# A change to a kernel

A Trainium2 kernel in raw Bass. Each change is traced through the code before it is run; then its result is given, and at the end why.

## The inputs

From the reference program:

~~~python
D_MODEL = 1024
BATCH = 1
SEQ = 1024
DEPTH = 2
HEAD_DIM = 64
BRANCH_WIDTH = D_MODEL
A_Q_HEADS = BRANCH_WIDTH // HEAD_DIM
A_KV_HEADS = 2
A_WINDOW = 128
B_Q_HEADS = BRANCH_WIDTH // HEAD_DIM
B_KV_HEADS = 4
B_PAIRS = ((128, 1), (512, 4), (2048, 16))
N_GROUPS = len(B_PAIRS)
BLOCK = 128
ROT_DIM = HEAD_DIM // 4
ROPE_THETA = 500000.0
EPS = 1e-6
N_MIXERS = 2
N_A = (DEPTH + 1) // 2
N_B = DEPTH // 2
A_COLS = (A_Q_HEADS + 2 * A_KV_HEADS) * HEAD_DIM + BRANCH_WIDTH
B_GROUP_COLS = (B_Q_HEADS + 2 * B_KV_HEADS) * HEAD_DIM
B_COLS = N_GROUPS * B_GROUP_COLS + BRANCH_WIDTH
SCALE = HEAD_DIM ** -0.5
GRID_W = 64
CTX_LEN = 256
N_HEADS = 8
KV_HEADS = 2
GROUP = N_HEADS // KV_HEADS
HEAD_DIM_2 = D_MODEL // N_HEADS
Q_DIM = N_HEADS * HEAD_DIM_2
KV_DIM = KV_HEADS * HEAD_DIM_2
AXIS_DIM = HEAD_DIM_2 // 2
AXIS_PAIRS = AXIS_DIM // 2
ROPE_THETA_2 = 10000.0
Q_BLOCK = 128
ATTN_SCALE = 1.0 / math.sqrt(HEAD_DIM_2)
POOL_WINDOWS = (2, 4, 8, 16)
D_FF = 2816
CONV_W = 3
def setup_inputs(seed=0):
    out = dict(first_inputs(seed))
    for name, value in second_inputs(seed + 1).items():
        if name != "x":
            out[name + "_2"] = value
    return out
def setup_inputs(seed=0):
    import zlib
    import numpy as np
    out = dict(_drawn_inputs(seed))
    spreads = {}
    factors = {'norm_a': 8.0,
     'q_gain_a': 8.0,
     'k_gain_a': 8.0,
     'sinks_a': 8.0,
     'norm_b': 8.0,
     'q_gain_b': 8.0,
     'k_gain_b': 8.0,
     'g_pre_mix_2': 30.28,
     'g_post_ffn_2': 23.6,
     'g_q_2': 64.0,
     'g_k_2': 64.0,
     'b_pool_2': 200.0,
     'pool_scale_2': 200.0,
     'conv_b_2': 200.0,
     'c_2': 2.736,
     'ctx_2': 8.0,
     'c_ctx_2': 8.0,
     'b_mod_2': 8.0,
     'g_post_mix_2': 50.023,
     'g_pre_ffn_2': 8.0,
     'w_qkv_2': 8.0,
     'w_o_2': 8.0,
     'w_pool_2': 8.0,
     'w_up_2': 2.721,
     'conv_w_2': 2.99,
     'w_down_2': 2.721}
    for name, (base, spread) in spreads.items():
        noise = np.random.default_rng([zlib.crc32(name.encode()), seed]).standard_normal(out[name].shape)
        drawn = base * np.exp(spread * noise) if base else spread * noise
        out[name] = __import__('jax').numpy.asarray(drawn.astype(out[name].dtype))
    for name, factor in factors.items():
        out[name] = (out[name] * factor).astype(out[name].dtype)
    return out
~~~

## The kernel

This version passes the check below. Parts that the changes do not touch are left out, as marked.

~~~python
from contextlib import ExitStack
import numpy as np
import concourse.bass as bass
from concourse import mybir
F32 = mybir.dt.float32
F32R = mybir.dt.float32r
ALU = mybir.AluOpType
ACT = mybir.ActivationFunctionType
AX_X = mybir.AxisListType.X
P = 128
D = 1024
KT = D // P
TILES = 8
EPS = 1e-6
HD = 64
# ... lines 16 to 29 left out
class Count:
    made = []
    def __init__(self, nc, ctx, name):
        self.sem, self.base = ctx.enter_context(nc.semaphore(name)), 0
        Count.made.append(self)
    def at(self, n):
        return self.base + n
    def passed(self, n):
        self.base += n
class Core:
# ... lines 40 to 111 left out
        self.x_new = Count(nc, ctx, "x_new")
# ... lines 113 to 137 left out
        self.n_turned = Count(nc, ctx, "n_turned")
        self.n_columns = Count(nc, ctx, "n_columns")
        self.n_high = Count(nc, ctx, "n_high")
        self.n_low = Count(nc, ctx, "n_low")
        self.n_columns_dve = Count(nc, ctx, "n_columns_dve")
        self.combined = Count(nc, ctx, "combined")
        self.combined_high = Count(nc, ctx, "combined_high")
        self.combined_low = Count(nc, ctx, "combined_low")
        self.combined_low_dve = Count(nc, ctx, "combined_low_dve")
# ... lines 147 to 176 left out
        for c, base in zip(Count.made, mark):
            c.base = base
    def sb(self, stack, name, shape, dt=F32):
        self.n += 1
        return stack.enter_context(self.nc.sbuf_tensor(f"{name}_{self.n}", shape, dt))
def bcast(ap, n):
    return ap.unsqueeze(2).broadcast_to([ap.shape[0], ap.shape[1], n])
class Weights:
    RING = 4
    HALVES = 2
    def __init__(self, core, st, w, chunk0=0, at=None):
        self.core, self.w, self.chunk0, self.cw = core, w, chunk0, w.shape[3]
# ... lines 189 to 203 left out
        core, KH = self.core, KT // self.HALVES
# ... lines 205 to 211 left out
        pool.nop(nofuse=True)
# ... lines 213 to 218 left out
        core = self.core
        pool.wait_ge(core.raw0.sem, core.raw0.at(16))
        pool.nop(nofuse=True)
# ... lines 222 to 225 left out
        pool.nop(nofuse=True)
        pool.tensor_tensor(lo, raw, hi.bitcast(F32), ALU.subtract).then_inc(core.split.sem, 1)
    def first_splits(self, pool, done=0):
        for k in range(done, self.RING):
            self.split(pool, 0, k)
def project(core, T, tokens_of, mtiles, weights, chunks, dest, add=False, side=None, store=None, silu=False, unsplit=None, old=None):
    nc, (t_hi, t_lo) = core.nc, T
    RING, HALVES = weights.RING, weights.HALVES
# ... lines 234 to 252 left out
    with ExitStack() as st:
        if side:
            side.buffers(st)
        with nc.Block() as block:
# ... lines 257 to 282 left out
            def _(pool):
                def splits(c, first):
                    for k in range(first, KT):
                        if k == RING - 1:
                            pool.wait_ge(core.acc.sem, core.acc.at(c * mtiles + 1))
                        else:
                            done = k + 1 if k < RING - 1 else k
# ... lines 290 to 391 left out
    at = (i % 4) * 2 * P + i // 4
# ... lines 393 to 395 left out
        self.core, self.source = core, source
    def buffers(self, st, tiles):
        core = self.core
# ... lines 399 to 407 left out
        core = self.core
# ... lines 409 to 413 left out
        core, ss, rs = self.core, self.ss[:, s:s + 1], self.rs[:, s:s + 1]
        pool.wait_ge(core.sq.sem, core.sq.at(m + 1))
        pool.nop(nofuse=True)
        pool.wait_ge(core.staged.sem, core.staged.at(m + 1))
        pool.nop(nofuse=True)
        pool.tensor_scalar(rs, ss, 1.0 / D, EPS, ALU.mult, ALU.add).then_inc(core.links_pool.sem, 1)
        pool.wait_ge(core.links_pool.sem, core.links_pool.at(m + 1))
        pool.nop(nofuse=True)
# ... lines 422 to 425 left out
        core = self.core
# ... lines 427 to 431 left out
        core = self.core
# ... lines 433 to 435 left out
def turn(core, tiles, stage, T=None, scale=None, shift=None, plain=None, ahead=None, kept=None):
# ... lines 437 to 550 left out
QUAD = 4
UNITS = QH // QUAD
UCOLS = (QUAD + 2) * HD
UOUT = QUAD * HD + 2 * QUAD
# ... lines 555 to 574 left out
def mixer(core, T, w, groups, masks, columns, weights_at, ahead=None, by_fours=None):
# ... lines 576 to 587 left out
    early = (core.early0, core.early1, core.early2, core.early3)
    gates = (core.gates0, core.gates1)
    with ExitStack() as st:
# ... lines 591 to 606 left out
        U = core.sb(st, "unit_rows", [P, 4, 2, UOUT])
# ... lines 608 to 638 left out
                    def at(stage, t=t, i=i):
                        lag = LAG[stage]
                        if isinstance(i, int) and not 0 <= i - lag < ITEMS:
                            return None
                        group = cur if t >= lag else before
                        if group is None:
                            return None
                        return At(i - lag, (t - lag) % TILES, group, u if t >= lag else u - 1)
# ... lines 647 to 670 left out
        with nc.Block() as block:
# ... lines 672 to 867 left out
            def _(act):
# ... lines 869 to 871 left out
                for k in range(KT):
                    half = (core.raw0, core.raw1)[k // (KT // 2)]
                    act.wait_ge(half.sem, half.at(16))
                    act.activation(w_hi[:, 0, k], raw[:, k], ACT.Copy).then_inc(core.up_hi.sem, 1)
                def step(act, at, t, i, u, more):
                    a = at("turn")
                    if a:
# ... lines 879 to 881 left out
                        act.activation(kT[:, 0, a.par], kbank, ACT.Copy).then_inc(core.kq_hi.sem, 1)
                        for which in range(2):
                            act.activation(q_high(which), q_turned(which), ACT.Copy).then_inc(core.kq_hi.sem, 1)
# ... lines 885 to 899 left out
                    if a:
                        if sinks:
                            act.wait_ge(core.mins.sem, core.mins.at(a.i + 1))
                        for h in range(QUAD):
# ... lines 904 to 907 left out
                            own = U[:, a.q, 0, QUAD * HD + h:QUAD * HD + h + 1]
                            total = U[:, a.q, 0, QUAD * HD + QUAD + h:QUAD * HD + QUAD + h + 1]
                            act.activation(x, x, ACT.Exp, bias=own, scale=-1.0, accum_out=total).then_inc(core.probs.sem, 1)
# ... lines 911 to 913 left out
                    if a:
# ... lines 915 to 918 left out
                        act.activation(dst, src, ACT.Copy).then_inc(core.probs_t_act.sem, 1)
# ... lines 920 to 930 left out
                    if a:
# ... lines 932 to 934 left out
                        act.activation(z[:, a.q], zbank, ACT.Copy).then_inc(core.acc_used_act.sem, 1)
                    a = at("fold")
                    if a and a.g.final:
                        act.wait_ge(core.turned.sem, core.turned.at(a.i - FINAL + 1))
                        act.activation(a.g.columns(columns, a.unit - a.g.first, a.t), y_bank, ACT.Copy).then_inc(core.turned_used.sem, 1)
                walk(act, step)
            @block.vector
            def _(dve):
# ... lines 943 to 956 left out
                def step(dve, at, t, i, u, more):
# ... lines 958 to 965 left out
                    if a:
# ... lines 967 to 982 left out
                        if sinks:
                            own = U[:, a.q, 0, QUAD * HD:QUAD * HD + QUAD]
# ... lines 985 to 987 left out
                            dve.tensor_tensor(own, own, sink, ALU.min).then_inc(core.links_act.sem, 1)
                            dve.wait_ge(core.links_act.sem, core.links_act.at(a.i + 1))
                            dve.tensor_tensor(extra[:, a.q, 0], own, sink, ALU.subtract).then_inc(core.mins.sem, 1)
# ... lines 991 to 1031 left out
                    if a:
                        own, total = U[:, a.q, 0, QUAD * HD:QUAD * HD + QUAD], U[:, a.q, 0, QUAD * HD + QUAD:UOUT]
# ... lines 1034 to 1039 left out
                        if a.g.earlier is not None:
# ... lines 1041 to 1053 left out
                            else:
                                dve.tensor_tensor(total, wsum[:, a.par, 0], wsum[:, a.par, 1], ALU.add)
                                dve.tensor_copy(own, least[:, a.par]).then_inc(core.weighed.sem, 1)
# ... lines 1057 to 1098 left out
def latent_attention(core, q, columns, gain, gain_dram, rotary, kT_hi, kT_lo, v, v_low, ahead):
# ... lines 1100 to 1107 left out
    with ExitStack() as st:
# ... lines 1109 to 1126 left out
        with nc.Block() as block:
# ... lines 1128 to 1286 left out
            def _(act):
                def q_high(act, t, c):
                    act.wait_ge(core.kq_turned.sem, core.kq_turned.at(2 * t + c + 1))
                    act.activation(qT_hi[:, 4 * c:4 * c + 4], q_bank, ACT.Copy).then_inc(core.kq_hi.sem, 1)
# ... lines 1291 to 1299 left out
                def take_factors(p):
                    if not isinstance(p, int) or p > 0:
                        act.wait_ge(core.heads_out.sem, core.heads_out.at(p))
                    act.activation(factors[:], factor_bank, ACT.Copy).then_inc(core.parts_act.sem, 1)
                def tile(act, t, first, more):
                    for h in range(QH2):
                        n = t * QH2 + h
                        some = not (first and h < 2)
                        for g in range(3):
# ... lines 1309 to 1313 left out
                            act.activation(pt(pT_hi, h, g), by_tiles(pt_bank(h % 2, g)), ACT.Copy).then_inc(core.probs_t_act.sem, 1)
# ... lines 1315 to 1322 left out
                act.activation(v_hi[:], v, ACT.Copy).then_inc(core.values_high.sem, 1)
# ... lines 1324 to 1410 left out
RKB = 4 * D
Z_AT, RAW_AT, SUMS_AT, HI0_AT, HI1_AT, LO0_AT = 0, 28 * RKB, 30 * RKB, 63 * RKB // 2, 35 * RKB, 77 * RKB // 2
EARLY = 4
QUARTER = 512
PAIRS = TILES // 2
# ... lines 1416 to 1418 left out
class Combined:
    def __init__(self, core, base):
        self.core = core
        core.n += 1
        self.z = core.nc.alloc_sbuf_tensor_at(f"columns_combined_{core.n}", [P, PAIRS, 2, 7, 4, P], F32R, offset=base + Z_AT)
        self.raw = core.nc.alloc_sbuf_tensor_at(f"up_raw_{core.n}", [P, 4, QUARTER], F32, offset=base + RAW_AT)
    def quarters(self, j, part, a, b):
        return self.z[:, j, part, a:b].rearrange("p q k t -> p (q k t)")
# ... lines 1427 to 1430 left out
def combine(core, dve, own, j):
    b11, b21, b12, b22 = own
    dve.tensor_tensor(b11, b12, b11, ALU.subtract).then_inc(core.combined.sem, 1)
    dve.wait_ge(core.combined.sem, core.combined.at(4 * j + 1))
    dve.tensor_tensor(b12, b22, b12, ALU.subtract).then_inc(core.combined.sem, 1)
    dve.wait_ge(core.combined.sem, core.combined.at(4 * j + 2))
    dve.tensor_tensor(b22, b22, b11, ALU.subtract).then_inc(core.combined.sem, 1)
    dve.wait_ge(core.combined.sem, core.combined.at(4 * j + 3))
    dve.tensor_tensor(b21, b22, b21, ALU.subtract).then_inc(core.combined.sem, 1)
# ... lines 1440 to 1443 left out
class FeedForward:
    ORDER = ((0, 0, 0, True, 1), (5, 6, 1, True, 2), (4, 3, 2, True, 2), (1, 1, 0, False, 1), (2, 5, 1, False, 3),
             (6, 2, 2, False, 2), (3, 4, 3, True, 3))
    def __init__(self, core, combined, base, x_at, y, w_up, w_down, conv, hidden_dram, tail):
        self.core, self.combined, self.y, self.w_up, self.w_down = core, combined, y, w_up, w_down
        self.conv, self.hidden_dram, self.tail = conv, hidden_dram, tail
        core.n += 1
        def place(name, shape, dt, offset):
            return core.nc.alloc_sbuf_tensor_at(f"{name}_{core.n}", shape, dt, offset=offset)
        self.raw = combined.raw
        self.sums = place("up_sums", [P, 3, QUARTER], F32, base + SUMS_AT)
        self.hi = [place("up_high_even", [P, 7, 4, P], F32R, base + HI0_AT), place("up_high_odd", [P, 7, 4, P], F32R, base + HI1_AT)]
        self.lo = [place("up_low_even", [P, 7, 4, P], F32R, base + LO0_AT), place("up_low_odd", [P, 7, 4, P], F32R, x_at + 4 * RKB)]
        self.gate = place("gates", [P, PAIRS, 2, P], F32, x_at)
        self.val = place("values", [P, PAIRS, 2, P], F32, x_at + RKB)
        self.cv = place("hidden", [P, 2, TILES * P], F32, x_at + 2 * RKB)
        self.down_raw = place("down_raw", [P, 2, D], F32, base + RAW_AT)
        self.down_hi = place("down_high", [P, 2, D], F32R, base + RAW_AT + 2 * RKB)
        self.down_lo = place("down_low", [P, 2, D], F32R, base + RAW_AT + 4 * RKB)
        self.h_raw = place("hidden_columns", [P, 2, 512], F32, base + RAW_AT + 6 * RKB)
        self.h_hi = place("hidden_high", [P, 2, 512], F32R, base + LO0_AT)
        self.h_lo = place("hidden_low", [P, 2, 512], F32R, base + LO0_AT + RKB)
# ... lines 1466 to 1483 left out
    def sync(self, sp):
        core, combined, cv, stored, final = self.core, self.combined, self.cv, self.stored, self.final
# ... lines 1486 to 1512 left out
        self.walk(sp, lambda sp, f, s: down(0, f, s))
        for f in range(FT):
            down(1, f, f % 2)
# ... lines 1516 to 1526 stand in the diff
        for n in range(3):
            a, b, src = self.parts(n)
            pool.wait_ge(core.up_hi.sem, core.up_hi.at(3 * f + n + 1))
            pool.nop(nofuse=True)
            pool.tensor_tensor(self.flat(self.lo, s)[:, a * QUARTER:b * QUARTER], src.rearrange("p q n -> p (q n)"),
                               self.flat(self.hi, s)[:, a * QUARTER:b * QUARTER].bitcast(F32), ALU.subtract).then_inc(core.up_lo.sem, 1)
    def gpsimd(self, pool):
        core = self.core
        pool.wait_ge(core.x_kept.sem, core.x_kept.at(0))
        pool.nop(nofuse=True)
        def step(pool, f, s):
            if not self.final(f):
                self.low(pool, f + 1, 1 - s)
        self.walk(pool, step)
        for f in range(FT):
# ... lines 1542 to 1553 stand in the diff
        core = self.core
        if n == 0:
            act.wait_ge(core.raw0.sem, core.raw0.at(16 * f + 16))
# ... lines 1557 to 1559 left out
        act.activation(self.flat(self.hi, s)[:, a * QUARTER:b * QUARTER], src.rearrange("p q n -> p (q n)"), ACT.Copy).then_inc(core.up_hi.sem, 1)
    def scalar(self, act):
        core, gate, val, cv, bank, final, high = self.core, self.gate, self.val, self.cv, self.bank, self.final, self.high
        conv, stored, downs = self.conv, self.stored, self.downs
        def split(h, f, s):
# ... lines 1565 to 1570 left out
            act.activation(self.down_hi[:, s], self.down_raw[:, s], ACT.Copy).then_inc(core.down_hi.sem, 1)
            act.activation(self.h_hi[:, s], self.h_raw[:, s], ACT.Copy).then_inc(core.down_hi.sem, 1)
        def step(act, f, s):
            act.wait_ge(core.products.sem, core.products.at(7 * f + 1))
            need(act, core.gate_used, 2 * f)
            act.activation(pairs(gate, 0), by_pairs(bank(s, 0)), ACT.Copy).then_inc(core.parts_act.sem, 1)
            if not final(f):
                if isinstance(f, int) and f == 0:
                    act.wait_ge(core.combined_low.sem, core.combined_low.at(0))
                    act.wait_ge(core.combined_low_dve.sem, core.combined_low_dve.at(0))
# ... lines 1581 to 1583 left out
            act.activation(pairs(val, 1), by_pairs(bank(s, 2)), ACT.Copy).then_inc(core.parts_act.sem, 1)
# ... lines 1585 to 1589 left out
            act.activation(pairs(gate, 0), by_pairs(bank(s, 0)), ACT.Copy).then_inc(core.parts_act.sem, 1)
# ... lines 1591 to 1606 left out
        for h in range(2):
# ... lines 1608 to 1612 left out
                    core.enter(self.tail.mark)
                    self.tail.scalar_early(act, f)
                    core.enter(self.mark)
# ... lines 1616 to 1625 stand in the diff
        a11, a12, a21, a22 = (self.raw[:, n] for n in range(4))
        s1, s2, s4 = (self.sums[:, n] for n in range(3))
        s3 = a21
# ... lines 1629 to 1637 left out
        core, gate, val, cv, bank, final = self.core, self.gate, self.val, self.cv, self.bank, self.final
# ... lines 1639 to 1693 left out
                dve.tensor_copy(self.y[:, 4 * h + b // 2, 512:D], core.ps[:, b, :]).then_inc(core.acc_used_dve.sem, 1)
    def tensor(self, pe):
        core, nc, hi, lo, combined, final = self.core, self.core.nc, self.hi, self.lo, self.combined, self.final
# ... lines 1697 to 1708 stand in the diff
                elif start:
                    need(pe, core.parts_dve, 5 * f - 10 + (2, 3, 5)[b - 1])
                elif b == 1:
# ... lines 1712 to 1743 left out
        core = self.core
# ... lines 1745 to 1750 left out
class Residual:
    SLOTS = TILES + 8
    def __init__(self, core, base, top, X, kept, factor_row, scale, shift, ahead):
        self.core, self.X, self.kept, self.combined = core, X, kept, ahead.combined
        self.factor_row, self.scale, self.shift, self.ahead = factor_row, scale, shift, ahead
# ... lines 1756 to 1762 stand in the diff
        self.ss = core.stats[:, 0:2 * TILES].rearrange("p (n m) -> p n m", n=2)
        self.rs = core.stats[:, 4 * TILES:6 * TILES].rearrange("p (n m) -> p n m", n=2)
    def tile_at(self, i, lag):
        m = i - lag
        return m if 0 <= m < TILES else None
    def own(self, j):
        t = self.tmp[j % 2]
        return t[:, 0, 0], t[:, 0, 1], t[:, 1, 0], t[:, 1, 1]
    def whole(self, j):
        return self.tmp[j % 2][:].rearrange("p m h n -> p (m h n)")
    def sync(self, sp):
        core = self.core
# ... lines 1775 to 1781 stand in the diff
                sp.wait_ge(core.ready1.sem, core.ready1.at(8 * m + 8))
        for m in range(TILES):
            sp.wait_ge(core.x_new.sem, core.x_new.at(m + 1))
            sp.dma_start(self.kept[:, m], self.X[:, m]).then_inc(core.x_kept.sem, 16)
    def gpsimd(self, pool):
        core, rs = self.core, self.rs
        for i in range(self.SLOTS):
            for n, lag, mean, done in ((0, 0, core.y_mean, core.y_rstd), (1, 2, core.n_mean, core.n_rstd)):
                m = self.tile_at(i, lag)
                if m is not None:
                    pool.wait_ge(mean.sem, mean.at(m + 1))
# ... lines 1793 to 1806 stand in the diff
        done, mean = [core.y_squared, core.n_squared], [core.y_mean, core.n_mean]
        used = []
        def square(n, m, src):
            if used:
                act.wait_ge(*used[-1])
            act.activation(self.junk[:], src, ACT.Square, accum_out=self.ss[:, n, m:m + 1]).then_inc(done[n].sem, 1)
            used.append((done[n].sem, done[n].at(m + 1)))
            act.wait_ge(*used[-1])
            act.activation(self.rs[:, n, m:m + 1], self.ss[:, n, m:m + 1], ACT.Identity, scale=1.0 / D, bias=core.eps[:]).then_inc(mean[n].sem, 1)
        for i in range(self.SLOTS):
            m = self.tile_at(i, 2)
# ... lines 1818 to 1828 stand in the diff
                act.wait_ge(core.n_turned.sem, core.n_turned.at(m + 1))
                if m == 2:
                    act.wait_ge(core.x_new.sem, core.x_new.at(2))
                if j >= 2 and m % 2 == 0:
                    act.wait_ge(core.combined_low.sem, core.combined_low.at(j - 1))
                    act.wait_ge(core.combined_low_dve.sem, core.combined_low_dve.at(j - 1))
                for k in range(4):
                    act.activation(self.own(j)[2 * (m % 2)][:, k * P:(k + 1) * P], ps[:, 2 * (m % 4), k * P:(k + 1) * P], ACT.Identity,
# ... lines 1837 to 1839 left out
                square(0, m, X[:, m])
            m = self.tile_at(i, 5)
            if m is not None:
# ... lines 1843 to 1856 stand in the diff
            m = self.tile_at(i, 3)
            if m is not None:
                dve.wait_ge(core.n_rstd.sem, core.n_rstd.at(m + 1))
# ... lines 1860 to 1874 stand in the diff
                dve.wait_ge(core.n_turned.sem, core.n_turned.at(m + 1))
                if j >= 2 and m % 2 == 0:
                    dve.wait_ge(core.combined_low.sem, core.combined_low.at(j - 1))
                    dve.wait_ge(core.combined_low_dve.sem, core.combined_low_dve.at(j - 1))
                for k in range(4):
                    dve.tensor_scalar(self.own(j)[2 * (m % 2) + 1][:, k * P:(k + 1) * P], ps[:, 2 * (m % 4) + 1, k * P:(k + 1) * P],
                                      self.scale[:, 4 + k:5 + k], self.shift[:, 4 + k:5 + k], ALU.mult, ALU.add).then_inc(core.n_columns_dve.sem, 1)
            m = self.tile_at(i, 1)
            if m is not None:
# ... lines 1884 to 1890 left out
                dve.tensor_tensor(y, y, self.old[:, m], ALU.add).then_inc(core.x_new.sem, 1)
            m = self.tile_at(i, 6)
            if m is not None:
                j = m // 2
                dve.wait_ge(core.n_high.sem, core.n_high.at(m + 1))
                dst, high, src = ((self.combined.quarters(j, 1, 2, 3), self.combined.quarters(j, 0, 2, 3), self.own(j)[3]) if m % 2 else
# ... lines 1897 to 1908 stand in the diff
            pe.wait_ge(core.n_rows.sem, core.n_rows.at(m + 1))
            if m >= 4:
                pe.wait_ge(core.n_columns.sem, core.n_columns.at(4 * (m - 3)))
# ... lines 1912 to 1915 left out
            last.then_inc(core.n_turned.sem, 1)
    def passed(self):
        core, n = self.core, TILES
        for c, each in ((core.y_squared, n), (core.y_mean, n), (core.y_rstd, n), (core.y_scaled, n), (core.x_new, n), (core.n_squared, n),
                        (core.n_mean, n), (core.n_rstd, n), (core.n_rows, n), (core.n_turned, n), (core.n_columns, 4 * n),
                        (core.n_columns_dve, 4 * n), (core.n_high, n), (core.n_low, n), (core.combined, 2 * n), (core.combined_high, PAIRS),
                        (core.combined_low, PAIRS), (core.combined_low_dve, PAIRS), (core.x_kept, 16 * n), (core.post_row, 16), (core.ready0, 8 * n), (core.ready1, 8 * n)):
            c.passed(each)
class Final:
    def __init__(self, core, base, X, kept, factor_row, out):
        self.core, self.X, self.kept, self.factor_row, self.out = core, X, kept, factor_row, out
        at = core.nc.alloc_sbuf_tensor_at
        self.factor = at("final_factor", [P, D], F32, offset=base)
        self.junk = at("final_squares", [P, 2, D], F32, offset=base + RKB)
        self.old = at("final_old_rows", [P, TILES, D], F32, offset=base + 3 * RKB)
        self.ss, self.rs = core.stats[:, 0:TILES], core.stats[:, 4 * TILES:5 * TILES]
    def sync_early(self, sp, f):
        core = self.core
# ... lines 1934 to 1936 left out
        if f < TILES:
            sp.dma_start(self.old[:, f], self.kept[:, f]).then_inc((core.ready0 if f < EARLY else core.ready1).sem, 16)
        if f >= FT - EARLY:
            self.store(sp, f - (FT - EARLY))
    def store(self, sp, m):
        core = self.core
        sp.wait_ge(core.x_new.sem, core.x_new.at(m + 1))
        sp.dma_start(self.out[0, m * P:(m + 1) * P, :], self.X[:, m]).then_inc(core.loads.sem, 16)
    def sync(self, sp):
        core = self.core
# ... lines 1947 to 1950 left out
        core = self.core
# ... lines 1952 to 1967 left out
        core, rs = self.core, self.rs
        pool.wait_ge(core.y_mean.sem, core.y_mean.at(m + 1))
        pool.nop(nofuse=True)
# ... lines 1971 to 1977 left out
    def vector_tile(self, dve, m):
        core, y = self.core, self.X[:, m]
# ... lines 1980 to 1987 left out
        dve.tensor_tensor(y, y, self.old[:, m], ALU.add).then_inc(core.x_new.sem, 1)
# ... lines 1989 to 1996 left out
    def passed(self):
        core, n = self.core, TILES
        for c, each in ((core.y_squared, n), (core.y_mean, n), (core.y_rstd, n), (core.y_scaled, n), (core.x_new, n), (core.post_row, 16),
# ... lines 2000 to 2038 left out
        self.core, self.vectors, self.w, self.chunk0, self.chunks = core, vectors, w, chunk0, chunks
# ... lines 2040 to 2045 left out
        core = self.core
# ... lines 2047 to 2053 left out
        core, nv, links = self.core, self.nv, self.core.links_dve
# ... lines 2055 to 2068 left out
        core, nc = self.core, self.core.nc
# ... lines 2070 to 2078 left out
        core = self.core
# ... lines 2080 to 2085 left out
        core, n = self.core, self.chunks
# ... lines 2087 to 2097 left out
class Latents:
    SLOTS = ALL_TILES + 3
    def __init__(self, core, st, X, kept, ctx_rows, w, gain_k, tables, tables_dram, kT, v, rows, lines, scales, shifts):
        self.core, self.X, self.kept, self.ctx_rows, self.w, self.gain_k_dram = core, X, kept, ctx_rows, w, gain_k
# ... lines 2102 to 2104 left out
        at, self.ends = core.nc.alloc_sbuf_tensor_at, core.nc.sbuf_base
# ... lines 2106 to 2136 left out
        core = self.core
# ... lines 2138 to 2157 left out
        core, w_hi, w_lo, raw, t4 = self.core, self.w_hi, self.w_lo, self.raw, self.t
# ... lines 2159 to 2196 left out
    def scalar(self, act):
        core, ps = self.core, self.core.ps
# ... lines 2199 to 2206 left out
        def high(n):
# ... lines 2208 to 2211 left out
            act.activation(self.w_hi[:, c, k], self.raw[:, (n // 2) % 2, n % 2], ACT.Copy).then_inc(core.high.sem, 1)
# ... lines 2213 to 2216 left out
        for i in range(self.SLOTS):
# ... lines 2218 to 2221 left out
            if t is not None:
                act.wait_ge(core.n_turned.sem, core.n_turned.at(t + 1))
                if t == 0:
                    act.wait_ge(core.x_new.sem, core.x_new.at(2))
# ... lines 2226 to 2236 left out
                act.activation(self.T_hi[:, t % 2], self.tmp[:], ACT.Copy).then_inc(core.hi_done.sem, 1)
# ... lines 2238 to 2244 left out
            if t is not None:
# ... lines 2246 to 2248 left out
                act.activation(self.k_rows[:, t % 2], ps[:, 4 + t % 2, 0:KV2 * HD2], ACT.Copy).then_inc(core.parts_act.sem, 1)
                act.activation(self.v[:, t], ps[:, 4 + t % 2, KV2 * HD2:], ACT.Copy).then_inc(core.parts_act.sem, 1)
# ... lines 2251 to 2254 left out
                if t >= CTX_TILES:
# ... lines 2256 to 2259 left out
                    act.activation(self.X[:, m, 512:D], ps[:, 7, :], ACT.Copy).then_inc(core.acc_used_act.sem, 1)
# ... lines 2261 to 2268 left out
    def vector(self, dve):
        core, ps, t4 = self.core, self.core.ps, self.t
        def normed(t):
            dve.wait_ge(core.y_rstd.sem, core.y_rstd.at(t + 1))
            if t >= 1:
                dve.wait_ge(core.n_turned.sem, core.n_turned.at(t))
# ... lines 2275 to 2283 left out
        for n in range(2):
            dve.tensor_tensor(self.pre[:, n], self.pre[:, n], self.rows.gain, ALU.mult).then_inc(core.x_new.sem, 1)
# ... lines 2286 to 2288 left out
        for i in range(self.SLOTS):
            t = self.tile(i)
            if t is not None:
                dve.wait_ge(core.n_turned.sem, core.n_turned.at(t + 1))
                if t == 0:
                    dve.wait_ge(core.x_new.sem, core.x_new.at(2))
# ... lines 2295 to 2344 left out
    def tensor(self, pe):
        core, nc, ps = self.core, self.core.nc, self.core.ps
        def product(t, c, bank, done):
# ... lines 2348 to 2356 left out
            last.then_inc(done.sem, 1)
        for i in range(self.SLOTS):
            t = self.tile(i)
            if t is not None:
# ... lines 2361 to 2365 left out
                last.then_inc(core.n_turned.sem, 1)
# ... lines 2367 to 2398 left out
        core, n = self.core, ALL_TILES
# ... lines 2400 to 2408 left out
class RowVectors:
    def __init__(self, core, vcol, mod, pre_ffn):
        self.core, self.vcol, self.mod, self.pre_ffn = core, vcol, mod, pre_ffn
        self.gain = vcol("g_pre_mix")
    def vector(self, dve, cols):
        core, vcol, mod, pre_ffn = self.core, self.vcol, self.mod, self.pre_ffn
        done = core.shifted
        dve.tensor_tensor(cols[:, 0], vcol("g_post_ffn", 0), mod[0][:, 40:48], ALU.mult).then_inc(done.sem, 1)
        dve.tensor_scalar(cols[:, 1], mod[1][:, 8:16], 1.0, None, ALU.add).then_inc(done.sem, 1)
        for i in range(2):
            dve.tensor_scalar(pre_ffn[i][:], mod[i][:, 32:40], 1.0, None, ALU.add).then_inc(done.sem, 1)
        dve.tensor_tensor(cols[:, 4], vcol("g_post_ffn", 1), mod[1][:, 40:48], ALU.mult).then_inc(done.sem, 1)
        dve.tensor_tensor(cols[:, 5], vcol("g_post_mix", 0), mod[0][:, 16:24], ALU.mult).then_inc(done.sem, 1)
        dve.tensor_copy(cols[:, 2], mod[1][:, 0:8]).then_inc(done.sem, 1)
        dve.tensor_tensor(cols[:, 3], vcol("g_post_mix", 1), mod[1][:, 16:24], ALU.mult).then_inc(done.sem, 1)
        dve.wait_ge(done.sem, done.at(8))
        dve.tensor_tensor(cols[:, 1], cols[:, 1], vcol("g_pre_mix", 1), ALU.mult).then_inc(done.sem, 1)
        for i in range(2):
            dve.tensor_tensor(pre_ffn[i][:], pre_ffn[i][:], vcol("g_pre_ffn", i), ALU.mult).then_inc(done.sem, 1)
class PoolMix:
    SLOTS = TILES + 18
    def __init__(self, core, base, x_at, X, kept, rows, I, scale, shift, ahead):
        self.core, self.X, self.kept, self.rows, self.I = core, X, kept, rows, I
        self.scale, self.shift, self.combined, self.ahead = scale, shift, ahead.combined, ahead
        self.used = []
        core.n += 1
        def at(name, shape, dt, offset):
            return core.nc.alloc_sbuf_tensor_at(f"{name}_{core.n}", shape, dt, offset=base + offset)
        R = RKB
        self.old = at("pool_old_rows", [P, 2, D], F32, 0)
# ... lines 2439 to 2464 left out
    def own(self, j):
        t = self.tmp[:, j % 2]
        return t[:, 0, 0], t[:, 0, 1], t[:, 1, 0], t[:, 1, 1]
    def whole(self, j):
        return self.tmp[:, j % 2].rearrange("p m h n -> p (m h n)")
    def tile_at(self, i, lag, early):
        m = i - lag
        return m if 0 <= m < TILES and (lag <= 6 and m < EARLY) == early else None
    def sync_early(self, sp, f):
        core, I = self.core, self.I
        if f == 0:
            sp.wait_ge(core.products.sem, core.products.at(0))
            sp.wait_ge(core.row_vectors.sem, core.row_vectors.at(16))
            sp.dma_start(self.old[:, 0], self.kept[:, 0]).then_inc(core.ready0.sem, 16)
            sp.dma_start(self.f_post[:], self.rows[0].partition_broadcast(P)).then_inc(core.post_row.sem, 16)
        if f == 1:
            sp.dma_start(self.old[:, 1], self.kept[:, 1]).then_inc(core.ready1.sem, 16)
# ... lines 2482 to 2492 left out
        if f in (9, 11):
            m = 2 + (f - 9) // 2
            sp.wait_ge(core.x_new.sem, core.x_new.at(m - 1))
            sp.dma_start(self.old[:, m % 2], self.kept[:, m]).then_inc((core.ready0, core.ready1)[m % 2].sem, 16)
    def sync(self, sp):
        core = self.core
        for m in range(EARLY, TILES):
            sp.wait_ge(core.x_new.sem, core.x_new.at(m - 1))
            sp.dma_start(self.old[:, m % 2], self.kept[:, m]).then_inc((core.ready0, core.ready1)[m % 2].sem, 16)
# ... lines 2502 to 2523 left out
        core = self.core
# ... lines 2525 to 2535 left out
        core = self.core
# ... lines 2537 to 2540 left out
    def gpsimd_slot(self, pool, i, early):
        core, rs = self.core, self.rs
        def rstd(n, m, mean, done):
            pool.wait_ge(mean.sem, mean.at(m + 1))
            pool.nop(nofuse=True)
            pool.tensor_tensor(rs[:, n, m:m + 1], rs[:, n, m:m + 1], core.minus_half[:, 0:1], ALU.pow).then_inc(done.sem, 1)
# ... lines 2547 to 2574 left out
    def scalar_slot(self, act, i, early):
        core, X, ps = self.core, self.X, self.core.ps
        done = [core.y_squared, core.x_squared, core.mixed_squared, core.n_squared]
# ... lines 2578 to 2663 left out
        core, X, ps, rs = self.core, self.X, self.core.ps, self.rs
# ... lines 2665 to 2755 left out
        core, nc, ps, H, L, B = self.core, self.core.nc, self.core.ps, self.H, self.L, self.B
# ... lines 2757 to 2812 left out
        core, n = self.core, TILES
# ... lines 2814 to 2861 left out
def build(nc, I, out, stop=None):
    with ExitStack() as ctx:
        core = Core(nc, ctx)
        core.ps = ctx.enter_context(nc.psum_tensor("ps", [P, 8, 512], F32))
        core.ident = core.sb(ctx, "identity", [P, P])
        core.ones = core.sb(ctx, "ones", [P, P])
        core.minus_half = core.sb(ctx, "minus_half", [P, 24])
        core.eps = core.sb(ctx, "eps", [P, 1])
# ... lines 2870 to 2876 left out
        core.stats = core.sb(ctx, "statistics", [P, 8 * TILES])
# ... lines 2878 to 2880 left out
        base = nc.sbuf_base
        top = base + 35 * RKB + 160
# ... lines 2883 to 2996 left out
        combined = [Combined(core, base) for _ in range(2)]
# ... lines 2998 to 3090 left out
~~~

## The check

Each version is built for the chip and then run in the instruction-level simulator with its race detector on. The run must end, and the outputs must be finite and agree with the reference within bounds. A version can fail by a data race, a semaphore race, a deadlock, NaN or inf, wrong values, a read of memory that it has not written, or a refusal by the build. The simulator fills memory that was never written with NaN and refuses most reads of bytes that still belong to an earlier tile.

## Change 1, to the kernel above

~~~diff
--- before.py
+++ after.py
@@ -1516,11 +1516,12 @@
             core.enter(self.tail.mark)
             self.tail.sync_early(sp, f)
             core.enter(self.mark)
-    def first_low(self, pool):
+    def first_low(self, pool, early=False):
         core = self.core
         core.enter(self.mark)
-        pool.wait_ge(core.n_turned.sem, core.n_turned.at(0))
-        pool.nop(nofuse=True)
+        if not early:
+            pool.wait_ge(core.n_turned.sem, core.n_turned.at(0))
+            pool.nop(nofuse=True)
         self.low(pool, 0, 0)
     def low(self, pool, f, s):
         core = self.core
@@ -1542,12 +1543,13 @@
             core.enter(self.tail.mark)
             self.tail.gpsimd_early(pool, f)
             core.enter(self.mark)
-    def first_high(self, act):
+    def first_high(self, act, early=False):
         core = self.core
         core.enter(self.mark)
-        act.wait_ge(core.n_turned.sem, core.n_turned.at(0))
-        act.wait_ge(core.combined_low.sem, core.combined_low.at(-1))
-        act.wait_ge(core.combined_low_dve.sem, core.combined_low_dve.at(-1))
+        if not early:
+            act.wait_ge(core.n_turned.sem, core.n_turned.at(0))
+            act.wait_ge(core.combined_low.sem, core.combined_low.at(-1))
+            act.wait_ge(core.combined_low_dve.sem, core.combined_low_dve.at(-1))
         for n in range(3):
             self.high(act, 0, 0, n)
     def high(self, act, f, s, n):
@@ -1616,10 +1618,11 @@
             for b in range(0, 8, 2):
                 act.wait_ge(core.acc.sem, core.acc.at(8 * h + b + 1))
                 act.activation(self.y[:, 4 * h + b // 2, 0:512], core.ps[:, b, :], ACT.Copy).then_inc(core.acc_used_act.sem, 1)
-    def first_sums(self, dve):
+    def first_sums(self, dve, early=False):
         core = self.core
         core.enter(self.mark)
-        dve.wait_ge(core.n_turned.sem, core.n_turned.at(-1))
+        if not early:
+            dve.wait_ge(core.n_turned.sem, core.n_turned.at(-1))
         self.weight_sums(dve, 0)
     def weight_sums(self, dve, f):
         core = self.core
@@ -1697,12 +1700,9 @@
         h_hi, h_lo, down_hi, down_lo = self.h_hi, self.h_lo, self.down_hi, self.down_lo
         def step(pe, f, s):
             for n, (w, z, b, start, part) in enumerate(self.ORDER):
-                if isinstance(f, int) and f == 0 and n < 2:
-                    if n == 0:
-                        pe.wait_ge(core.n_low.sem, core.n_low.at(0))
-                    else:
-                        pe.wait_ge(core.combined_low.sem, core.combined_low.at(0))
-                        pe.wait_ge(core.combined_low_dve.sem, core.combined_low_dve.at(0))
+                if isinstance(f, int) and f == 0 and n < 3:
+                    done = (core.n_low, core.combined_low_dve, core.combined_low)[n]
+                    pe.wait_ge(done.sem, done.at(0))
                 pe.wait_ge(core.up_lo.sem, core.up_lo.at(3 * f + part))
                 if n == 0:
                     need(pe, core.parts_act, 3 * f - 3)
@@ -1756,7 +1756,7 @@
         at = core.nc.alloc_sbuf_tensor_at
         self.junk = at("residual_squares", [P, D], F32, offset=base + 21 * RKB)
         self.nrows = at("residual_rows", [P, 2, D], F32, offset=base + 23 * RKB)
-        self.old = at("residual_old_rows", [P, TILES, D], F32, offset=top)
+        self.old = at("residual_old_rows", [P, TILES, D], F32, offset=base + 13 * RKB)
         self.factor = at("residual_factor", [P, D], F32, offset=base + 22 * RKB)
         self.tmp = [at("residual_columns_even", [P, 2, 2, QUARTER], F32, offset=base + 26 * RKB),
                     at("residual_columns_odd", [P, 2, 2, QUARTER], F32, offset=top)]
@@ -1775,7 +1775,7 @@
         sp.dma_start(self.factor[:], self.factor_row.partition_broadcast(P)).then_inc(core.post_row.sem, 16)
         for m in range(TILES):
             sp.dma_start(self.old[:, m], self.kept[:, m]).then_inc((core.ready0, core.ready1)[m % 2].sem, 16)
-            if m == 3:
+            if m == 1:
                 self.combined.load(sp, self.ahead.w_up, 0)
             if m % 2:
                 sp.wait_ge(core.ready0.sem, core.ready0.at(8 * m + 8))
@@ -1793,14 +1793,14 @@
                     pool.nop(nofuse=True)
                     pool.tensor_tensor(rs[:, n, m:m + 1], rs[:, n, m:m + 1], core.minus_half[:, 0:1], ALU.pow).then_inc(done.sem, 1)
             m = self.tile_at(i, 7)
-            if m is not None and m % 2 and m < TILES - 1:
+            if m is not None and m % 2 and m < TILES // 2:
                 j = m // 2
                 pool.wait_ge(core.combined_high.sem, core.combined_high.at(j + 1))
                 pool.nop(nofuse=True)
                 pool.tensor_tensor(self.combined.quarters(j, 1, 3, 5), self.whole(j)[:, 0:2 * QUARTER],
                                    self.combined.quarters(j, 0, 3, 5).bitcast(F32), ALU.subtract).then_inc(core.combined_low.sem, 1)
-            if i == 13:
-                self.ahead.first_low(pool)
+            if i == 1:
+                self.ahead.first_low(pool, early=True)
                 core.enter(self.mark)
     def scalar(self, act):
         core, X, ps = self.core, self.X, self.core.ps
@@ -1818,11 +1818,8 @@
             if m is not None:
                 act.wait_ge(core.x_new.sem, core.x_new.at(m + 1))
                 square(1, m, X[:, m])
-            m = self.tile_at(i, 7)
-            if m is not None and m % 2:
-                j = m // 2
-                act.wait_ge(core.combined.sem, core.combined.at(4 * j + 4))
-                act.activation(self.combined.quarters(j, 0, 3, 7), self.whole(j), ACT.Copy).then_inc(core.combined_high.sem, 1)
+            if i != TILES + 4:
+                self.combined_high(act, i)
             m = self.tile_at(i, 4)
             if m is not None:
                 j = m // 2
@@ -1843,14 +1840,24 @@
                 j = m // 2
                 act.wait_ge(core.n_columns_dve.sem, core.n_columns_dve.at(4 * m + 4))
                 act.wait_ge(core.n_columns.sem, core.n_columns.at(4 * m + 4))
+                if j in (1, 2):
+                    act.wait_ge(core.x_new.sem, core.x_new.at((1, TILES)[j - 1]))
                 if j == PAIRS - 1:
                     act.wait_ge(core.n_turned.sem, core.n_turned.at(TILES))
                 dst, src = ((self.combined.quarters(j, 0, 2, 3), self.own(j)[3]) if m % 2 else
                             (self.combined.quarters(j, 0, 0, 2), self.tmp[j % 2][:, 0].rearrange("p h n -> p (h n)")))
                 act.activation(dst, src, ACT.Copy).then_inc(core.n_high.sem, 1)
-            if i == 12:
-                self.ahead.first_high(act)
+            if i == TILES + 4:
+                self.combined_high(act, i)
+            if i == 1:
+                self.ahead.first_high(act, early=True)
                 core.enter(self.mark)
+    def combined_high(self, act, i):
+        core, m = self.core, self.tile_at(i, 7)
+        if m is not None and m % 2:
+            j = m // 2
+            act.wait_ge(core.combined.sem, core.combined.at(4 * j + 4))
+            act.activation(self.combined.quarters(j, 0, 3, 7), self.whole(j), ACT.Copy).then_inc(core.combined_high.sem, 1)
     def vector(self, dve):
         core, X, rs, ps = self.core, self.X, self.rs, self.core.ps
         for i in range(self.SLOTS):
@@ -1860,15 +1867,8 @@
                 if m >= 2:
                     dve.wait_ge(core.n_turned.sem, core.n_turned.at(m - 1))
                 dve.tensor_scalar(self.nrows[:, m % 2], X[:, m], rs[:, 1, m:m + 1], None, ALU.mult).then_inc(core.n_rows.sem, 1)
-            m = self.tile_at(i, 7)
-            if m is not None and m % 2:
-                j = m // 2
-                dve.wait_ge(core.combined_high.sem, core.combined_high.at(j + 1))
-                if m == TILES - 1:
-                    dve.tensor_tensor(self.combined.quarters(j, 1, 3, 5), self.whole(j)[:, 0:2 * QUARTER],
-                                      self.combined.quarters(j, 0, 3, 5).bitcast(F32), ALU.subtract).then_inc(core.combined_low.sem, 1)
-                dve.tensor_tensor(self.combined.quarters(j, 1, 5, 7), self.whole(j)[:, 2 * QUARTER:],
-                                  self.combined.quarters(j, 0, 5, 7).bitcast(F32), ALU.subtract).then_inc(core.combined_low_dve.sem, 1)
+            if i < TILES + 4:
+                self.combined_low(dve, i)
             m = self.tile_at(i, 4)
             if m is not None:
                 j = m // 2
@@ -1897,12 +1897,29 @@
                                   (self.combined.quarters(j, 1, 0, 2), self.combined.quarters(j, 0, 0, 2),
                                    self.tmp[j % 2][:, 0].rearrange("p h n -> p (h n)")))
                 dve.tensor_tensor(dst, src, high.bitcast(F32), ALU.subtract).then_inc(core.n_low.sem, 1)
-                if m % 2:
+                if m % 2 and m != TILES - 3:
+                    if m == TILES - 1:
+                        combine(core, dve, self.own(j - 1), j - 1)
                     dve.wait_ge(core.n_low.sem, core.n_low.at(m + 1))
                     combine(core, dve, self.own(j), j)
-            if i == 11:
-                self.ahead.first_sums(dve)
+            if i >= TILES + 5:
+                self.combined_low(dve, i - 1)
+            if i == 0:
+                self.ahead.first_sums(dve, early=True)
                 core.enter(self.mark)
+    def combined_low(self, dve, i):
+        core, m = self.core, self.tile_at(i, 7)
+        if m is not None and m % 2:
+            j = m // 2
+            dve.wait_ge(core.combined_high.sem, core.combined_high.at(j + 1))
+            if j == PAIRS - 1:
+                dve.wait_ge(core.combined_low_dve.sem, core.combined_low_dve.at(j))
+                dve.wait_ge(core.combined_low.sem, core.combined_low.at(j))
+            dve.tensor_tensor(self.combined.quarters(j, 1, 5, 7), self.whole(j)[:, 2 * QUARTER:],
+                              self.combined.quarters(j, 0, 5, 7).bitcast(F32), ALU.subtract).then_inc(core.combined_low_dve.sem, 1)
+            if m > TILES // 2:
+                dve.tensor_tensor(self.combined.quarters(j, 1, 3, 5), self.whole(j)[:, 0:2 * QUARTER],
+                                  self.combined.quarters(j, 0, 3, 5).bitcast(F32), ALU.subtract).then_inc(core.combined_low.sem, 1)
     def tensor(self, pe):
         core, nc, ps = self.core, self.core.nc, self.core.ps
         for m in range(TILES):
~~~

### Trace

1. The hunks, in order.
- `first_low`, `first_high`, `first_sums`: an `early` flag that skips the waits on `n_turned`, `combined_low` and `combined_low_dve`.
- `FeedForward.tensor`: at f=0, product 0 waits `n_low`, product 1 `combined_low_dve`, product 2 `combined_low`.
- `Residual.old`: moved from `top` to `base + 13 * RKB`.
- `sync`: `combined.load` moves from m==3 to m==1.
- `gpsimd`: Pool keeps the low part of quarters 3:5 for m=1,3; `first_low` moves to i==1.
- `scalar`: `combined_high` becomes a method, called later in slot 12; new `x_new` waits for j=1,2; `first_high` at i==1.
- `vector`: `combined_low` becomes a method, run a slot late from i=13; the combine of pair 2 moves to m==7; `first_sums` at i==0.

2. Placement of `old`. RKB is 4096 bytes, so `old` (8 rows of 4096) covers 13..21 RKB. `junk` is 21..22, `factor` 22..23, `nrows` 23..25, `tmp[0]` 26..28. `z` holds 7 RKB per pair, 3.5 per part, 0.5 per quarter. So `old[0]` (13..14) is pair 1, part 1, quarters 5:7, and `old[1..7]` (14..21) is all of pair 2. No overlap with `raw` (28..30), `tmp[1]` (35 RKB + 160 bytes, 2 RKB) or `lo[0]` (38.5..42).

3. Can `z` overwrite `old` before it is added? Pair 2 is first written by `n_high` at m=4, slot 9, after `x_new.at((1, TILES)[j - 1])`, that is x_new 8. The eighth add is in Vector slot 8 and carries that increment, so every row has been read. Pair 1 quarters 5:7 of part 1 are written at Vector slot 10, after `combined_high.at(2)`, which follows ScalarE's x_new 1 wait. Vector slot 8 needs nothing from ScalarE slot 9: its `combined_low` needs `combined_high.at(1)` from slot 8, its n_low for m=2 needs n_high from slot 7. Ordered, without a cycle.

4. Early weights: `first_sums` in Vector slot 0 needs `raw`, which SP loads at m==1 before its `ready` waits, so SP depends on no engine there. `first_high` sits at the end of ScalarE slot 1, after `square(0, 0)` and `square(0, 1)`, which read X; the x_new wait of lag 2 first comes in slot 2. Pool's `first_low` in slot 1 follows the y_rstd work of tiles 0 and 1. The chain is load, sums, high, low, with no return path in the printed lines. The body of `weight_sums` is left out.

5. What did the removed waits protect? `hi[0]` (31.5..35), `sums` (30..31.5) and `lo[0]` meet no Residual buffer now that `old` has left 35..43. The removed `combined_low.at(-1)` also ordered pair 2's reads of `tmp[0]` before pair 3's low writes: pair 3, part 1, quarters 3:7 lie at 26..28, exactly `tmp[0]`. The new method replaces this with `combined_low_dve.at(3)` and `combined_low.at(3)` when j is 3. Closed.

6. The tail by hand. ScalarE slot 12: n_high for m=7 (needs `n_columns_dve.at(32)`, from Vector slot 11), then `combined_high` for m=5, waiting combined 12. Vector slot 13: waits n_high 8, n_low for m=7, combine of pair 2 (combined 9..12), waits n_low 8, combine of pair 3 (13..16), then `combined_low(dve, 12)` waiting `combined_high.at(3)`. ScalarE slot 14 gives `combined_high` 4 after combined 16; Vector slot 15 runs `combined_low(dve, 14)`. SLOTS is 16, so both fit, and no pair is skipped or repeated: slots 8, 10, then 13 and 15. `combined` ends at 16 = 2 * TILES.

7. The combine of pair 2 has lost its own n_low wait. Does it overwrite what n_low still reads? n_low for m=4 reads own 0 and 1, for m=5 own 3. The first operation writes b11 (own 0). `n_columns_dve` 32 is incremented in Vector slot 11, behind n_low m=4 of slot 10; ScalarE waits for it before n_high 8, and Vector waits n_high 8. VectorE is strict FIFO in the Trainium skill's TensorE page, and its Vector page says the next op does not start until the pipe empties. Own 3 is written by the third operation only, after waits on combined 9 and 10, whose producers are queued behind n_low m=5. Own 2 is not read by n_low; own 1 was read by m=4. The ScalarE reads are covered by n_high. These are writes after reads only, so the read-after-write warning of that page does not bear.

8. Does `combined_low` admit a mixed count? Pool gives 1 and 2, Vector 3 and 4. Vector waits `combined_low.at(2)` at lag 4, m=6, slot 10, before its first increment in slot 13. Waits at 1 and 2 can be met by Pool alone. Total 4, as `passed` says. Tile reuse: j=2 needs pair 0 in slot 8, j=3 pair 1 in slot 10, both produced first in those slots.

9. TensorE waits. Product 1 uses z 6, product 2 z 3. Quarters 5:7 finish with `combined_low_dve`, 3:5 with `combined_low`, and both low writes follow the high part. Later z 5 and 4 stand behind both waits. PoolMix's split of the two counters is left out, but the removed Residual lines use the same pairing.

10. Pair 3's high writes over `junk`, `factor` and `nrows` remain behind `n_turned.at(TILES)`. `n_low` reaches 25.5..26 at most, short of `tmp[0]`. Operands keep their engines and memories.

11. The riskiest accesses are the pair 2 writes over `old[1..7]`, closed by x_new 8, and the pair 2 combine, closed by the n_high 8 chain. What remains are the unseen bodies of `weight_sums` and PoolMix. The forecast is that the version passes.

Verdict before the run: it passes the check (chance of passing: 80 in 100).

### Result

The version passed the check.

## Why change 1 passed

A near version failed with a data race:

~~~text
RaceCondition: Single-core race (core 0)
WRITE(columns_combined_149_25607) without proper synchronization with prior op READ(residual_columns_even_25671) which is DVE instruction #3660, but this WRITE is only synchronized with DVE instructions through #3659.
Prior Instruction I-28021 : DVE TensorTensor wait:S[combined_high]>=3 out=[dt.float32r@columns_combined_149_25607_set+20480:[[28672, 128], [1, 1024]]] in=[dt.float32@residual_columns_even_25671_set+1024:[[2048, 128], [1, 1024]], dt.float32@columns_combined_149_25607_set+16896:[[28672, 128], [1, 1024]]] op=AluOpType.subtract  update:S[combined_low_dve]++1
[cut]
~~~

From that version to this one:

~~~diff
--- before.py
+++ after.py
@@ -1913,4 +1913,7 @@
             j = m // 2
             dve.wait_ge(core.combined_high.sem, core.combined_high.at(j + 1))
+            if j == PAIRS - 1:
+                dve.wait_ge(core.combined_low_dve.sem, core.combined_low_dve.at(j))
+                dve.wait_ge(core.combined_low.sem, core.combined_low.at(j))
             dve.tensor_tensor(self.combined.quarters(j, 1, 5, 7), self.whole(j)[:, 2 * QUARTER:],
                               self.combined.quarters(j, 0, 5, 7).bitcast(F32), ALU.subtract).then_inc(core.combined_low_dve.sem, 1)
~~~

The easiest place to break is `tmp[0]`, at 26 to 28 RKB. Pair 3, part 1, quarters 3:7 of `z` lie on the same bytes. Pair 2's two low subtractions read `tmp[0]`, and pair 3's write over it, so the reads must finish first.

Before the change, `first_high` made ScalarE wait `combined_low.at(-1)` and `combined_low_dve.at(-1)`, likely 3 of 4, ahead of the last `combined_high`. Vector waits for that count, so the reads were covered. `early=True` drops those waits. Vector also now runs pair 2's low part after pair 3's combine, so `combined_high.at(4)` proves only the combine.

The lines under `if j == PAIRS - 1:` restore the order: `combined_low_dve.at(3)` for quarters 5:7 and `combined_low.at(3)` for 3:5. The near version lacks exactly these. Its message's prior read writes offset +20480 = 2·7168 + 3584 + 5·512, which is pair 2, part 1, quarter 5, and reads `tmp[0]` from +1024. That read covers 27..28 RKB, and in the printed code the only later write to `z` there is pair 3's 5:7 subtraction, on Vector. Being synchronized only through #3659 fits a wait that reaches back to the last combine.

The deciding rule comes from the message: the checker does not take order on VectorE's queue alone as completion of an earlier VectorE read. Any effect on a chip is not run.

The trace in hindsight. The forecast was right. Step 5 decided it: it found the 26..28 RKB overlap, the removed `combined_low.at(-1)` and the two replacement waits. The near run supports that reason.

Step 7 overstates the Vector page with "the next op does not start until the pipe empties". The same page adds that a next op that is not held starts earlier. The message also shows a write after read on that one engine reported as a race, so queue order alone does not close it. The order holds through the waits the step also names: n_high 8 for own 0, and combined 9 and 10 for own 3.

Step 11 ranks other accesses as riskiest; the near run's fault was the overlap of step 5. Step 10's "Operands keep their engines and memories" is false for pair 2: its 3:5 low subtraction moved from Pool (m=5 under `m < TILES - 1`) to Vector (`m > TILES // 2`), as step 8's count already has it. The slot and count recounts in steps 6 and 8 hold.

Steps 4 and 9 rested on left-out bodies of `weight_sums` and PoolMix; the pass settles those for the simulator.

To carry over. When an edit drops waits on one engine and delays reads on another, list which buffers the old chain kept apart, and check that a later write over aliased bytes stands behind a wait that proves the reads complete, or an explicit drain, even on the same queue.
